# Reordered interleaving of head, gate, pool, branch and weight-keeping steps in the mixer phase, with split halves for the first two BA jobs

A Trainium2 kernel in Tile, reviewed for correctness before it was run.

## The reference

~~~python
import jax, jax.numpy as jnp
from jax import lax
import numpy as np
D_MODEL = 1024
BATCH = 1
SEQ = 1024
DEPTH = 1
N_META = 16
HGRN_HEAD_V = 128
HGRN_WIDTH = D_MODEL // 2
HGRN_HEADS = HGRN_WIDTH // HGRN_HEAD_V
HGRN_EXPAND = 128
HGRN_KDIM = HGRN_HEADS * HGRN_EXPAND
CHUNK = 64
POOL_WINDOWS = (2, 4, 8, 16)
POOL_GROUPS = len(POOL_WINDOWS)
POOL_WIDTH = D_MODEL // 2
POOL_GROUP_DIM = POOL_WIDTH // POOL_GROUPS
D_FF = 2816
CONV_WIDTH = 3
EPS = 1e-6
LOG_FLOOR = 1e-30
SPLITS = (HGRN_KDIM, HGRN_KDIM, HGRN_WIDTH, HGRN_WIDTH, POOL_WIDTH, D_MODEL, D_MODEL)
IN_COLS = sum(SPLITS)
kernel_name = "hybrid_hgrn2_pool_convffn_trunk"
def rmsnorm(x, gain):
    xf = x.astype(jnp.float32)
    y = xf * lax.rsqrt(jnp.mean(xf * xf, axis=-1, keepdims=True) + EPS)
    return (y * gain.astype(jnp.float32)).astype(x.dtype)
def _hgrn2_chunk_step(state, xs):
    q, k, v, lf = xs
    c = q.shape[2]
    b = jnp.cumsum(lf, axis=2)
    o_inter = jnp.einsum('bhtk,bhkv->bhtv', q * jnp.exp(b), state)
    diff = b[:, :, :, None, :] - b[:, :, None, :, :]
    causal = (jnp.arange(c)[:, None] >= jnp.arange(c)[None, :])[None, None, :, :, None]
    decay = jnp.where(causal, jnp.exp(jnp.where(causal, diff, 0.0)), 0.0)
    scores = jnp.einsum('bhtk,bhtsk,bhsk->bhts', q, decay, k)
    o_intra = jnp.einsum('bhts,bhsv->bhtv', scores, v)
    b_last = b[:, :, -1, :]
    k_dec = k * jnp.exp(b_last[:, :, None, :] - b)
    new_state = jnp.exp(b_last)[..., None] * state + jnp.einsum('bhsk,bhsv->bhkv', k_dec, v)
    return new_state, o_inter + o_intra
def hgrn2(q, f_logit, i, g, lb, out_gain):
    bsz, L, _ = q.shape
    lb = lb.astype(jnp.float32)
    fl = f_logit.astype(jnp.float32)
    f = lb + (1.0 - lb) * jax.nn.sigmoid(fl)
    log_f = jnp.log(jnp.maximum(f, LOG_FLOOR))
    k = (1.0 - lb) * jax.nn.sigmoid(-fl)
    pad = CHUNK - N_META
    def prep(t, d):
        t = jnp.pad(t.astype(jnp.float32), ((0, 0), (pad, 0), (0, 0)))
        n = t.shape[1] // CHUNK
        return t.reshape(bsz, n, CHUNK, HGRN_HEADS, d).transpose(1, 0, 3, 2, 4)
    xs = (prep(q, HGRN_EXPAND), prep(k, HGRN_EXPAND), prep(i, HGRN_HEAD_V), prep(log_f, HGRN_EXPAND))
    state0 = jnp.zeros((bsz, HGRN_HEADS, HGRN_EXPAND, HGRN_HEAD_V), jnp.float32)
    _, o = lax.scan(_hgrn2_chunk_step, state0, xs)
    o = o.transpose(1, 0, 3, 2, 4).reshape(bsz, -1, HGRN_HEADS, HGRN_HEAD_V)[:, pad:]
    o = o * lax.rsqrt(jnp.mean(o * o, axis=-1, keepdims=True) + EPS)
    o = o.reshape(bsz, L, HGRN_WIDTH) * out_gain.astype(jnp.float32)
    return o * jax.nn.sigmoid(g.astype(jnp.float32))
def multiscale_pool(v, proj, scale):
    bsz, L, _ = v.shape
    vg = v.astype(jnp.float32).reshape(bsz, L, POOL_GROUPS, POOL_GROUP_DIM)
    cs0 = jnp.pad(jnp.cumsum(vg, axis=1), ((0, 0), (1, 0), (0, 0), (0, 0)))
    t1 = jnp.arange(1, L + 1)
    outs = []
    for gi, w in enumerate(POOL_WINDOWS):
        hi = cs0[:, 1:, gi]
        lo = jnp.pad(cs0[:, :L + 1 - w, gi], ((0, 0), (w - 1, 0), (0, 0)))
        cnt = jnp.minimum(t1, w).astype(jnp.float32)[None, :, None]
        outs.append((hi - lo) / cnt - vg[:, :, gi])
    pooled = jnp.stack(outs, axis=2)
    y = jnp.einsum('blgc,gcd->blgd', pooled, proj.astype(jnp.float32))
    return y.reshape(bsz, L, POOL_WIDTH) * scale.astype(jnp.float32)
def causal_dwconv(x, w, b):
    L = x.shape[1]
    xp = jnp.pad(x, ((0, 0), (CONV_WIDTH - 1, 0), (0, 0)))
    y = b
    for j in range(CONV_WIDTH):
        y = y + xp[:, j:j + L] * w[j]
    return y
def setup_inputs(seed: int = 0) -> dict:
    key = jax.random.key(seed)
    ks = jax.random.split(key, 24)
    nrm = lambda k, shape, s: jax.random.normal(k, shape, jnp.float32) * s
    gain = lambda k, shape: 1.0 + nrm(k, shape, 0.05)
    return {
        "x": nrm(ks[0], (BATCH, SEQ, D_MODEL), 1.0),
        "meta_tokens": nrm(ks[1], (N_META, D_MODEL), 1.0),
        "mix_norm_pre": gain(ks[2], (DEPTH, D_MODEL)),
        "mix_norm_post": gain(ks[3], (DEPTH, D_MODEL)),
        "w_in": nrm(ks[4], (DEPTH, D_MODEL, IN_COLS), D_MODEL ** -0.5),
        "hgrn_lower_bounds": nrm(ks[5], (DEPTH, HGRN_KDIM), 0.5),
        "hgrn_out_norm": gain(ks[6], (DEPTH, HGRN_WIDTH)),
        "w_branch_hgrn": nrm(ks[7], (DEPTH, HGRN_WIDTH, D_MODEL), HGRN_WIDTH ** -0.5),
        "pool_proj": nrm(ks[8], (DEPTH, POOL_GROUPS, POOL_GROUP_DIM, POOL_GROUP_DIM), POOL_GROUP_DIM ** -0.5),
        "pool_scale": gain(ks[9], (DEPTH, POOL_WIDTH)),
        "w_branch_pool": nrm(ks[10], (DEPTH, POOL_WIDTH, D_MODEL), POOL_WIDTH ** -0.5),
        "w_out": nrm(ks[11], (DEPTH, D_MODEL, D_MODEL), D_MODEL ** -0.5),
        "ffn_norm_pre": gain(ks[12], (DEPTH, D_MODEL)),
        "ffn_norm_post": gain(ks[13], (DEPTH, D_MODEL)),
        "ffn_w_gate": nrm(ks[14], (DEPTH, D_MODEL, D_FF), D_MODEL ** -0.5),
        "ffn_w_up": nrm(ks[15], (DEPTH, D_MODEL, D_FF), D_MODEL ** -0.5),
        "ffn_conv_w": nrm(ks[16], (DEPTH, CONV_WIDTH, D_FF), CONV_WIDTH ** -0.5),
        "ffn_conv_b": nrm(ks[17], (DEPTH, D_FF), 0.02),
        "ffn_w_down": nrm(ks[18], (DEPTH, D_FF, D_MODEL), D_FF ** -0.5),
    }
def reference(x, meta_tokens, mix_norm_pre, mix_norm_post, w_in, hgrn_lower_bounds, hgrn_out_norm,
              w_branch_hgrn, pool_proj, pool_scale, w_branch_pool, w_out, ffn_norm_pre, ffn_norm_post,
              ffn_w_gate, ffn_w_up, ffn_conv_w, ffn_conv_b, ffn_w_down):
    bsz = x.shape[0]
    meta = jnp.broadcast_to(meta_tokens[None].astype(x.dtype), (bsz, N_META, D_MODEL))
    h = jnp.concatenate([meta, x], axis=1)
    gam = jax.nn.softmax(hgrn_lower_bounds.astype(jnp.float32), axis=0)
    lbs = jnp.clip(jnp.cumsum(gam, axis=0) - gam[0], 0.0, 1.0)
    cuts = list(np.cumsum(SPLITS)[:-1])
    for l in range(DEPTH):
        u = rmsnorm(h, mix_norm_pre[l])
        proj = u @ w_in[l]
        q, f_logit, i_in, g_out, v_pool, gate_a, gate_b = jnp.split(proj, cuts, axis=-1)
        a = hgrn2(q, f_logit, i_in, g_out, lbs[l], hgrn_out_norm[l])
        p = multiscale_pool(v_pool, pool_proj[l], pool_scale[l])
        z = (jax.nn.sigmoid(gate_a.astype(jnp.float32)) * (a @ w_branch_hgrn[l])
             + jax.nn.sigmoid(gate_b.astype(jnp.float32)) * (p @ w_branch_pool[l]))
        h = h + rmsnorm(z @ w_out[l], mix_norm_post[l])
        u = rmsnorm(h, ffn_norm_pre[l])
        gt = causal_dwconv(u @ ffn_w_gate[l], ffn_conv_w[l], ffn_conv_b[l])
        y = (jax.nn.gelu(gt, approximate=True) * (u @ ffn_w_up[l])) @ ffn_w_down[l]
        h = h + rmsnorm(y, ffn_norm_post[l])
    return h[:, N_META:]
_drawn_inputs = setup_inputs
def setup_inputs(seed=0):
    import zlib
    import numpy as np
    out = dict(_drawn_inputs(seed))
    spreads = {}
    factors = {'ffn_conv_b': 4.908}
    for name, (base, spread) in spreads.items():
        noise = np.random.default_rng([zlib.crc32(name.encode()), seed]).standard_normal(out[name].shape)
        drawn = base * np.exp(spread * noise) if base else spread * noise
        out[name] = __import__('jax').numpy.asarray(drawn.astype(out[name].dtype))
    for name, factor in factors.items():
        out[name] = (out[name] * factor).astype(out[name].dtype)
    return out
~~~

## The kernel before

This version passed the check below.

Parts that the change does not touch are left out, as marked.

~~~python
from contextlib import ExitStack, nullcontext
import concourse.bass as bass
import concourse.tile as tile
from concourse import mybir
from concourse.masks import make_identity
from concourse._compat import with_exitstack
F32 = mybir.dt.float32
F32R = mybir.dt.float32r
U8 = mybir.dt.uint8
AF = mybir.ActivationFunctionType
ALU = mybir.AluOpType
P = 128
D = 1024
SEQ = 1024
NM = 16
L = SEQ + NM
KD = D // P
HALO = 2
T0 = NM - HALO
TQ = L - T0
CW = TQ // 3
TILES = ((0, 1), (2, 3, 4), (5, 6, 7))
KS = (range(8), range(7, -1, -1), range(8))
LAST = 2
LATE_ON_POOL = tuple(HALO + i * P for i in (4, 5, 6))
SEAM = (("W", "W", "W", "W", "W", "W", "0.take", "1.take 0.add W 0.square m.join 0.norm 1.add 1.square 1.norm"),
        ("", "0.feat | W 1.load", "W 1.feat m.joined m.take", "W m.add m.square", "W m.norm", "W", "m.feat 2.take 2.add", "2.square 3.take 2.norm 3.add", "W 3.square 4.take 3.norm 4.add 4.square 4.norm"),
        ("2.load", "W 2.feat", "W", "3.feat W quarters", "4.feat W 4.sums 4.t2 4.neg", "W 4.t1 4.b22",
         "5.take 4.d3 5.add 4.t3", "5.square 6.take 5.norm 6.add 4.t4", ""))
SEAM4 = ("6.square 5.feat 7.take 6.norm 7.add", "7.square 5.sums 7.norm", "6.feat 5.t2 5.neg 6.sums", "", "7.feat 6.t2 6.neg 7.sums", "7.t2 5.t1 6.t1", "", "7.neg 7.t1 5.b22", "6.b22 5.d3 6.d3 7.b22", "5.t3 7.d3 6.t3 7.t3 5.t4 6.t4 7.t4")
HEADS = 4
NCH = 8
FF = 2816
KF = FF // P
POOL_WINDOWS = (2, 4, 8, 16)
EPS = 1e-6
LOG_FLOOR = 1e-30
KT = 6
HT = 514
HN = HT - HALO
HP = 528
HO = 16 - HALO
EARLY = 4
EARLY_G = 2
SUMS_AT = {5: (2,), 6: (2, 1), 8: (3,), 9: (1, 3), 10: (1, 4), 11: (4, 0), 12: (0, 0)}
FM_SLOTS = 26
LP = 1088
U0 = LP - L
NRAW = 3
ZA = 4
AHEAD = 3
ORDER = ("h0 h1 PVp0 PVq0 h0 PVr0 h1 PVs0 h0 PVp1 h1 PVq1 h0 PVr1 h1 PVs1 h0 sp0 PVp2 h1 PVq2 h0 sp1 PVr2 h1 PVs2 "
         "h0 PVp3 h1 PVq3 h0 sp2 PVr3 h1 PVs3 h0 Gp2 h1 h0 h2 Gq2 h1 sp3 Gr2 h0 h2 Gs2 h3 h1 Gp3 h0 h2 Gq3 h3 h1 "
         "Gr3 h2 PP0 h3 Gs3 h2 PP1 h3 PP2 h2 PP3 h3 BBa0 h2 BBb0 h3 BBa1 h2 BBb1 h3 BBa2 h2 BBb2 h3 w0 BBa3 h3 h2 "
         "BBb3 h3 w1 BBa4 h2 BBb4 h3 w4 BBa5 h2 BBb5 sa0 w4 BBa6 h3 BBb6 sa1 sa2 w4 BBa7 w5 BBb7 w5 sa3 BA0 w5 BA1 "
         "w5 BA2 w2 BA3 w3 BA4 BA5 BA6 BA7")
POOLED = ()
VLOAD = 8
TRUNC = False
CH_ALL = [(0, 348), (348, 346), (694, 346)]
CH_Q = [(0, CW), (CW, CW), (2 * CW, CW)]
@with_exitstack
def trunk_kernel(ctx: ExitStack, tc: tile.TileContext, x, meta_tokens, mix_norm_pre,
                 mix_norm_post, w_in, hgrn_lower_bounds, hgrn_out_norm, w_branch_hgrn,
                 pool_proj, pool_scale, w_branch_pool, w_out, ffn_norm_pre, ffn_norm_post,
                 ffn_w_gate, ffn_w_up, ffn_conv_w, ffn_conv_b, ffn_w_down, out):
    nc = tc.nc
    act, dve, pool_e, pe = nc.scalar, nc.vector, nc.gpsimd, nc.tensor
    cnt = [0]
    const = ctx.enter_context(tc.tile_pool(name="const", bufs=1))
    upool = ctx.enter_context(tc.tile_pool(name="upool", bufs=2))
    wst = ctx.enter_context(tc.tile_pool(name="wst", bufs=3))
    PSUM = bass.MemoryType.PSUM
    stage = {}
    def open_pool(key, bufs, space=bass.MemoryType.SB):
        stage[key] = ExitStack()
        cnt[0] += 1
        stage[key, "p"] = stage[key].enter_context(
            tc.tile_pool(name=f"{key}{cnt[0]}", bufs=bufs, space=space, reuse_waits="tile"))
    def close_pool(*keys):
        for key in keys:
            stage[key].close()
    dram = ctx.enter_context(tc.tile_pool(name="dram", bufs=1, space=bass.MemoryType.DRAM))
    def nm(s):
        cnt[0] += 1
        return f"{s}_{cnt[0]}"
    def slot(n, dtype=F32, name="s"):
        return stage["fm", "p"].tile([P, n], dtype, tag="fm", name=nm(name), padded_shape=[P, LP])
    def ubig(dtype, name, n=KD * LP):
        return upool.tile([P, n], dtype, tag="u", name=nm(name), padded_shape=[P, KD * LP])
    def bank(name="ps"):
        return stage["ps", "p"].tile([P, 512], F32, tag="ps", name=nm(name))
    def pair(name):
        return stage["pf", "p"].tile([P, 1024], F32, tag="pf", name=nm(name))
    def pair_banks(name="pt"):
        t = pair(name)
        return t[:, :512], t[:, 512:]
    def wraw_tile():
        return wst.tile([P, 1024], F32, tag="wraw", name=nm("wraw"), bufs=NRAW)
    def small(shape, name, tag, bufs=4):
        return sm.tile(shape, F32, tag=tag, name=nm(name), bufs=bufs)
    def rr(a):
        return a.bitcast(F32)
    open_pool("fm", FM_SLOTS)
    stage["sm"] = ExitStack()
    sm = stage["sm"].enter_context(tc.tile_pool(name="sm", bufs=4))
    open_pool("ps", 8, PSUM)
    eps_t = const.tile([P, 1], F32, name="eps_t")
    dve.memset(eps_t, EPS)
    act.activation(small([P, 1], "std", "ns"), eps_t, AF.Sqrt)
    ident = const.tile([P, P], F32, name="ident")
    make_identity(nc, ident)
    onesm = slot(P, name="onesm")
    pool_e.memset(onesm, 1.0 / P)
    onesr = const.tile([P, P], F32R, name="onesr")
    pool_e.tensor_copy(onesr, onesm)
    def gain_bc(src, name):
        t = slot(D, name=name)
        nc.sync.dma_start(t, src[0].partition_broadcast(P))
        return t
    def wsplit(src, n_k, n_c, eng=dve):
        raw = wst.tile([P, n_k * n_c], F32, tag="wraw", name=nm("wraw"), bufs=NRAW, padded_shape=[P, 1024])
        with tc.issue_after(stage["after"].ins) if "after" in stage else nullcontext():
            stage["load"] = nc.sync.dma_start(raw.rearrange("p (k c) -> p k c", k=n_k), src)
        hi = wst.tile([P, n_k * n_c], F32R, tag="whi", name=nm("whi"), padded_shape=[P, 1024])
        lo = wst.tile([P, n_k * n_c], F32R, tag="wlo", name=nm("wlo"), padded_shape=[P, 1024])
        act.copy(hi, raw)
        eng.tensor_tensor(lo, raw, rr(hi), ALU.subtract)
        return [(hi.rearrange("p (k c) -> p k c", k=n_k), lo.rearrange("p (k c) -> p k c", k=n_k))]
    def wsplit2(*srcs):
        raw, (hi, lo) = wraw_tile(), (wst.tile([P, 1024], F32R, tag=t, name=nm(t)) for t in ("whi", "wlo"))
        views = [[t[:, i * 512 : (i + 1) * 512].rearrange("p (k c) -> p k c", k=4) for t in (raw, hi, lo)] for i in range(2)]
        for (r, _, _), src in zip(views, srcs):
            stage["load"] = nc.sync.dma_start(r, src)
        act.copy(hi, raw)
        dve.tensor_tensor(lo, raw, rr(hi), ALU.subtract)
        return [(h, l) for _, h, l in views]
    class Loader:
        def __init__(self, srcs, get=wsplit, first=None):
            self.srcs, self.get, self.got, self.at = srcs, get, [], 0
            self.ahead(first)
        def ahead(self, n=None):
            while len(self.got) < min(len(self.srcs), self.at + (n or AHEAD)):
                self.got += self.get(*self.srcs[len(self.got)])
        def next(self):
            self.at += 1
            return self.got[self.at - 1]
    def wblock(w, k0, n_k, c0, n_c):
        return w[k0 * P : (k0 + n_k) * P, c0 : c0 + n_c].rearrange("(k p) c -> p k c", p=P)
    def mm3(ps, a, b, first, last):
        (ahi, alo), (bhi, blo) = a, b
        pe.matmul(ps, ahi, bhi, start=first, stop=False)
        pe.matmul(ps, ahi, blo, start=False, stop=False)
        pe.matmul(ps, alo, bhi, start=False, stop=last)
    def proj(*a, **k):
        for banks in proj_parts(*a, **k):
            pass
        return banks
    def proj_parts(w, col, n_k, xs, chunks, ws=None, name="pj", by_bank=0, cuts=()):
        if ws is None:
            ws, = wsplit(wblock(w, 0, n_k, col, P), n_k, P)
        whi, wlo = ws
        banks = [bank(name) for _ in chunks][::-1]
        for k in range(n_k - by_bank):
            if k in cuts:
                yield banks
            for (lo, n), ps in zip(chunks, banks):
                xhi, xlo = xs(k, lo, n)
                pe.matmul(ps[:, :n], whi[:, k, :], xhi, start=(k == 0), stop=False)
                pe.matmul(ps[:, :n], whi[:, k, :], xlo, start=False, stop=False)
            for (lo, n), ps in zip(chunks, banks):
                xhi, _ = xs(k, lo, n)
                pe.matmul(ps[:, :n], wlo[:, k, :], xhi, start=False, stop=(k == n_k - 1))
        for (lo, n), ps in zip(chunks, banks):
            for k in range(n_k - by_bank, n_k):
                mm3(ps[:, :n], (whi[:, k, :], wlo[:, k, :]), xs(k, lo, n), False, k == n_k - 1)
        yield banks
    class Strassen:
        ORDER = ("P1", "P2", "P6", "P5", "P3", "P7", "P4")
        MOVING = dict(P1="b11", P2="b21", P3="b22", P4="t4", P5="t1", P6="t2", P7="t3")
        SECOND = ("P3", "P5", "P7")
        def __init__(self, units, run, early, quarters, base, halo, put, whole):
            self.units, self.run, self.early, self.bq, self.base = units, run, early, quarters, base
            self.halo, self.put, self.whole = halo, put, whole
            self.raws, self.sums, self.p1s, self.halves = {}, {}, {}, {}
            self.seq = []
            for e in range(0, early, 2):
                self.seq += [(e, "P1"), (e + 1, "P1"), (e, "P2"), (e + 1, "P2")]
            for u in run:
                self.seq += [(u, p) for p in self.ORDER if u >= early or p not in ("P1", "P2")]
            self.got, self.at, self.kept, self.begun = [], 0, [], {}
        def ahead(self, n):
            while len(self.got) < min(len(self.seq), self.at + n):
                i = len(self.got)
                if i % 2 == 0 and i // 2 < len(self.kept):
                    parts_, tags = self.kept[i // 2]
                    both = [wst.tile([P, 1024], F32R, tag=t, name=nm(t), bufs=NRAW) for t in tags]
                    for t, src in zip(both, parts_):
                        self.loaded = nc.sync.dma_start(rr(t), src)
                    for j in range(2):
                        self.got.append([t[:, j * 512 : j * 512 + 512].rearrange("p (k c) -> p k c", k=4) for t in both])
                    continue
                if i % 2 == 0:
                    self.hi = wst.tile([P, 1024], F32R, tag="whi", name=nm("whi"))
                    self.lo = wst.tile([P, 1024], F32R, tag="wlo", name=nm("wlo"))
                hi, lo = (t[:, (i % 2) * 512 : (i % 2) * 512 + 512].rearrange("p (k c) -> p k c", k=4)
                          for t in (self.hi, self.lo))
                src = self.operand(*self.seq[i])
                act.copy(hi, src)
                (pool_e if 4 <= i < 2 * self.early else dve).tensor_tensor(lo, src, rr(hi), ALU.subtract)
                self.got.append((hi, lo))
        def load_first(self, u):
            w, c = self.units[u]
            t = wraw_tile()
            nc.sync.dma_start(t.rearrange("p (k c) -> p k c", k=KD), wblock(w, 0, KD, c, P))
            v = t.rearrange("p (k c) -> p k c", k=KD)
            self.raws[u, "first"] = (v[:, :4], v[:, 4:])
        def load_unit(self, u):
            if (u, "raw") in self.raws:
                return
            w, c = self.units[u]
# ... lines 222 to 365 left out
    WIN = w_in[0]
    CQ, CF, CI, CG, CV, CA, CB = 0, 512, 1024, 1536, 2048, 2560, 3584
# ... lines 368 to 386 left out
    NPR = 4 * KF + 3 * HEADS
# ... lines 388 to 393 left out
    par = const.tile([P, NPR], F32, name="par")
# ... lines 395 to 397 left out
    lb = const.tile([P, HEADS], F32, name="lb")
    oml = const.tile([P, HEADS], F32, name="oml")
    def params():
# ... lines 401 to 403 left out
        gam = const.tile([P, HEADS], F32, name="gam")
        gsum = const.tile([P, HEADS], F32, name="gsum")
# ... lines 406 to 417 left out
    def split_wi(raw):
        if len(wi) < 3:
            hi, lo = (wst.tile([P, 1024], F32R, tag=t, name=nm(t)) for t in ("whi", "wlo"))
# ... lines 421 to 464 left out
    vd = dram.tile([NCH, P, 512], F32, name="vscr")
    vmd = dram.tile([NM, 512], F32, name="vmscr")
# ... lines 467 to 469 left out
    LEVELS = (2, 4, 8, 16, 32, 64)
    SB = 32
    masks = {}
    mbase = const.tile([P, SB], U8, name="mbase")
# ... lines 474 to 483 left out
    for i, h in enumerate(l for l in LEVELS if l < SB):
# ... lines 485 to 492 left out
        masks[h] = const.tile([P, SB // 2], U8, name=f"mask{h}")
        pool_e.tensor_copy(masks[h], mt[:, : SB // 2])
    HF = NM + HN
# ... lines 496 to 508 left out
    fdr, kdr = (dram.tile([HEADS, P, NM + L], F32, name=n) for n in ("fscr", "kscr"))
    kbdr = dram.tile([HEADS, P, SEQ], F32, name="kbscr")
    qdr = dram.tile([HEADS, P, TQ], F32, name="qscr")
    sgd = dram.tile([EARLY_G, P, TQ], F32, name="gscr")
# ... lines 513 to 714 left out
    def post_pp(g, pp):
# ... lines 716 to 720 left out
        phi[g], plo[g] = a, b_
    sas, sbs, z = {}, {}, {}
    sd = dram.tile([2 * KD, P, TQ], F32, name="sscr")
    GUNITS = [(k, j) for j in range(2) for k in "FQ"] + [(k, j) for k in "AB" for j in range(KD // 2)]
    def ghalo(u):
        return NM if GUNITS[u][0] == "F" else HALO
    def put_gate(u, i, h, a, b, c=None):
        kind, j = GUNITS[u]
        m, n = 2 * j + i, ghalo(u) + HN
        at = slice(n, n + HN) if h else slice(0, n)
        g = slot(at.stop - at.start, name="sg")
        dve.tensor_tensor(g, a, b, ALU.add)
        if c is not None:
            dve.tensor_tensor(g, g, c, ALU.add)
        if kind == "F":
            put_f(m, h, g)
            return
        if kind == "Q":
            nc.sync.dma_start(qdr[m, :, at], g)
            return
        act.activation(g, g, AF.Sigmoid)
        act.dma_start(sd[m + (KD if kind == "B" else 0), :, at], g)
    def load_gate(d, b, m):
        d[m] = slot(TQ, name="sa")
# ... lines 745 to 754 left out
    jobs = []
    def job(kind, i):
        if kind == "G":
            return (wblock(WIN, 0, KD, CG + i * P, P), KD, u_q, CH_Q, lambda r: post_g(i, r))
        if kind == "PV":
            return (wblock(WIN, 0, KD, CV + i * P, P), KD, u_all, CH_ALL, lambda r: post_pv(i, r))
        if kind == "PP":
            return (pool_proj[0, i].rearrange("(k c) d -> c k d", k=1), 1,
                    lambda k, lo, n: (pin[i][0][:, lo : lo + n], pin[i][1][:, lo : lo + n]), CH_Q,
                    lambda r: post_pp(i, r))
        if kind == "BA":
            return (wblock(w_branch_hgrn[0], 0, HEADS, i * P, P), HEADS, a_x, CH_Q, lambda r: post_branch(sas, i, r))
        return (wblock(w_branch_pool[0], 0, HEADS, i * P, P), HEADS, p_x, CH_Q, lambda r: post_branch(sbs, i, r))
    UP0 = EARLY
    BEGUN = [(e, p) for es in ((0, 1), (2, 3, UP0)) for p in ("P1", "P2") for e in es]
    KEPT = BEGUN + [(u, p) for u in (0, UP0) for p in Strassen.ORDER[2:]]
    kept = [[dram.tile([P, 1024], F32, name=f"kept{t}{h}") for h in "hl"] for t in range(len(KEPT) // 2)]
    def keep(*what, lo=None):
        tiles_ = [wst.tile([P, 1024], F32R, tag="whi", name=nm("whi"))]
        tiles_.append(wst.tile([P, 1024], F32R, tag="wlo", name=nm("wlo")) if lo is None else lo)
# ... lines 775 to 794 left out
    def keep_first(u):
        raw = wst.tile([P, 1024], F32R, tag="wraw", name=nm("wraw"), bufs=NRAW)
# ... lines 797 to 799 left out
    def keep_unit(u, w):
# ... lines 801 to 809 left out
        ADD, SUB = ALU.add, ALU.subtract
# ... lines 811 to 844 left out
        a, b = (slice(d.start + o, d.stop + o) for o in (0, 512))
        (b11h, b11l), (b21h, b21l), (b12h, b12l), (b22h, b22l) = (
            [rr(u[:, 4 * i : 4 * i + 4, c]) for u in (uhi, ulo)] for i, c in ((0, a), (1, a), (0, b), (1, b)))
        if a.start in t12:
            t1, t2 = t12[a.start]
        else:
            t1, t2 = halves_tmp(d.stop - d.start)
            dve.tensor_tensor(t2, b12l, b11l, ALU.subtract)
            dve.tensor_tensor(t1, b12h, b11h, ALU.subtract)
            dve.tensor_tensor(t1, t1, t2, ALU.add)
            dve.tensor_tensor(t2, b22h, t1, ALU.subtract)
            dve.tensor_tensor(t2, t2, b22l, ALU.add)
            yield
        put("t1", t1, s_, dve, gq)
        put("t2", t2, d, dve, gq)
        dve.tensor_tensor(t1, t2, b11h, ALU.subtract)
        dve.tensor_tensor(t1, t1, b11l, ALU.subtract)
        dve.tensor_tensor(t2, b21h, t2, ALU.subtract)
        dve.tensor_tensor(t2, t2, b21l, ALU.add)
        yield
        put("t3", t1, s_, dve, gq)
        put("t4", t2, d, dve, gq)
        yield
    ds = [slice(0, NM)] + [slice(NM + i * P, NM + (i + 1) * P) for i in range(4)]
    gates = Strassen([(WIN, dict(F=CF, Q=CQ, A=CA, B=CB)[k] + 2 * P * j) for k, j in GUNITS], range(len(GUNITS)),
                     EARLY, gq, NM, ghalo, put_gate, lambda u, i: None)
    vb = [bank("pv") for _ in range(2)]
    E = mybir.EngineType
    with tc.manual_schedule(engines={E.Activation, E.DVE, E.PE}):
        warm(14)
        n0, n1 = (norm_steps(rows_in[i], P, g1) for i in range(2))
        next(n0)
        next(n0)
        un0 = next(n0)
        f0 = feature_steps(un0, P, uhi, ulo, vtiles[0][0])
        split_wi(raws[0])
        next(f0)
        next(f0)
        next(f0)
        next(n1)
        next(f0)
        next(n1)
        un1 = next(n1)
        v_mm(vb[0], vtiles[0][0], 0)
        v_mm(vb[0], vtiles[0][0], 1)
        split_wi(raws[1])
        f1 = feature_steps(un1, P, uhi, ulo, vtiles[1][0])
        next(f1)
        next(f1)
        split_wi(raws[2])
        next(f1)
        next(f1)
        split_wi(raws[3])
        for i, j in ((0, 1), (1, 0), (0, 2), (1, 1), (0, 3), (1, 2), (1, 3)):
            for k in (2 * j, 2 * j + 1):
                v_mm(vb[i], vtiles[i][0], k)
        v_norm(2)
        v_norm(3)
        for i in range(2):
            v_feat(2 + i)
            v_norm(4 + i)
        for i in range(2):
            v_out(vb[i], vtiles[i][0])
        for i in range(2, len(vtiles)):
            ps = bank("pv")
            for k in range(KD):
                v_mm(ps, vtiles[i][0], k)
            if i < 5:
                v_feat(i + 2)
            if i == 5:
                v_feat(7)
                v_feat(8)
            v_norm(i + 4)
            if i == 3:
                params()
            if i == 5:
                for q in ("t2", "t1", "t3", "t4"):
                    two_halves(gq, q, NM)
                sums = [gate_steps(d) for d in ds]
            if i == len(vtiles) - 1:
                with tc.issue_after(loaded_row[-1].ins):
                    gl = Loader([job("G", h)[:2] + (P,) for h in range(EARLY_G)])
            for j in SUMS_AT.get(i, ()):
                next(sums[j], None)
            v_out(ps, vtiles[i][0])
        gates.load_first(0)
        gates.load_first(1)
        gates.ahead(2)
        for h in range(EARLY_G):
            src, n_k, xs, chunks, post = job("G", h)
            r = proj(None, 0, n_k, xs, chunks, ws=gl.next(), name="pg", by_bank=2 * h)
            if h == EARLY_G - 1:
                post(r)
            for j in SUMS_AT.get(9 + 2 * h, ()):
                next(sums[j], None)
            if h < EARLY_G - 1:
                post(r)
            if h == 0:
                dve.tensor_tensor(vm_hl[:NM], vm_hl[:NM], vm_low[:NM], ALU.add)
                nc.sync.dma_start(vmd, vm_hl[:NM])
                gates.load_first(2)
                gates.ahead(4)
            for j in SUMS_AT.get(10 + 2 * h, ()):
                next(sums[j], None)
        close_pool("ps")
        open_pool("pf", 4, PSUM)
        gates.load_first(3)
        for e in range(0, EARLY, 2):
            p = gates.start_pair(e)
            for f in [f[i] for i in range(2) for f in p]:
                f()
                for j in SUMS_AT.get(13, ()) if e == 0 else ():
                    next(sums[j], None)
    gates.finish()
    close_pool("pf")
    open_pool("ps", 8, PSUM)
    jobs_ = [(k.rstrip("ap"), i) for k, i in order if k[0].isupper() and k[-1] not in "bqrs"]
    branch = [o_ for o_ in jobs_ if o_[0] in ("BA", "BB")]
    assert jobs_[-len(branch) :] == branch
    loader = Loader([job(*o_)[:2] + (P, eng("w%s%d" % o_)) for o_ in jobs_[: -len(branch)]]
                    + [tuple(job(*o_)[0] for o_ in branch[i - i % 2 : i - i % 2 + 2]) for i in range(len(branch))],
                    lambda *a: wsplit(*a) if len(a) == 4 else wsplit2(*a), first=1)
    def split_z(c, k):
        n = len(TILES[c]) * P
        a = HALO + TILES[c][0] * P
        zc = slot(2 * n + (2 * HALO if c == 0 else 0), F32R, "zc")
        zh, zl = zc[:, :n], zc[:, n : 2 * n]
        act.copy(zh, z[k][:, a : a + n])
        dve.tensor_tensor(zl, z[k][:, a : a + n], rr(zh), ALU.subtract)
        if c == 0:
            zm = zc[:, 2 * n :]
            act.copy(zm[:, :HALO], z[k][:, :HALO])
            dve.tensor_tensor(zm[:, HALO:], z[k][:, :HALO], rr(zm[:, :HALO]), ALU.subtract)
            return zh, zl, zm
        return zh, zl
    z0 = []
    gens, after, halves_of = {}, {}, {}
    with tc.manual_schedule(engines={E.PE}):
        for kind, i in order:
            if kind == "sp":
                pool_split(i)
                continue
            if kind == "w":
                keep_first(i) if i < EARLY else next(keeps[i - EARLY])
                continue
            if kind == "sa":
                ahl[i] = split(heads[i]["o"], "a")
                continue
            if kind == "h":
                if i not in gens:
                    gens[i] = head_steps(i)
                next(gens[i], None)
                if not loader.at and "after" in stage:
                    loader.ahead()
                continue
            kind, part = kind.rstrip("abpqrs"), kind[-1]
            src, n_k, xs, chunks, post = job(kind, i)
            if part in "qr":
                next(halves_of[kind, i])
                continue
            if part in "bs":
                banks = next(halves_of[kind, i])
                loader.ahead()
                pay()
                after[kind, i] = post(banks)
                continue
            if kind in ("BA", "BB"):
                load_gate(sas if kind == "BA" else sbs, kind == "BB", i)
            ws = loader.next()
            if (kind, i) == ("BA", KD - 1):
                z0 = [split_z(0, k) for k in range(ZA)]
            if part in "ap":
                halves_of[kind, i] = proj_parts(None, 0, n_k, xs, chunks, ws=ws, name="p" + kind.lower(),
                                                cuts=(n_k // 2,) if part == "a" else range(n_k // 4, n_k, n_k // 4))
                next(halves_of[kind, i])
                continue
            banks = proj(None, 0, n_k, xs, chunks, ws=ws, name="p" + kind.lower(),
                         by_bank=2 if (kind, i) == ("BA", KD - 1) else 0)
            loader.ahead()
            pay()
            after[kind, i] = post(banks)
            if kind == "BA":
                dve.tensor_tensor(sas[i], sas[i], sbs[i], ALU.add)
                z[i] = sas[i]
    if TRUNC:
        close_pool("ps", "sm", "fm")
        return
    hs = dram.tile([TQ, D], F32, name="hscr")
    close_pool("ps")
    open_pool("pf", 4, PSUM)
    fq, v1 = {}, None
    for name, names in (("v1", ("b11h", "b11l", "b21h", "b21l")), ("v2", ("b22h", "b22l", "t1h", "t1l"))):
        n, o = (HP, HO) if name == "v1" else (HN, 0)
        t = ubig(F32R, name)[:, : 16 * n].rearrange("p (i k t) -> p i k t", i=4, k=4)
        v1 = v1 or t
        fq.update({q: [t[:, i, :, o : o + (HT if o else HN)]] for i, q in enumerate(names)})
    def add_quarters(*names):
        for q in names:
            two_halves(fq, q, HALO)
        halo_sums(fq, slice(0, HALO))
    g2 = gain_bc(mix_norm_post, "g2")
    g3 = gain_bc(ffn_norm_pre, "g3")
    wlos = [dram.tile([P, D], F32, name=f"wlos{k}") for k in range(KD)]
    def wo_load(c, k):
        raw = wraw_tile()
        nc.sync.dma_start(raw, w_out[0][k * P : (k + 1) * P])
        hi, lo = (wst.tile([P, D], F32R, tag=t, name=nm(t)) for t in ("whi", "wlo"))
        if c:
            nc.sync.dma_start(rr(lo), wlos[k])
        return c, k, raw, hi, lo
    def wo_split(c, k, raw, hi, lo):
        act.copy(hi, raw)
        if c == 0:
            pool_e.tensor_tensor(lo, raw, rr(hi), ALU.subtract)
            pool_e.dma_start(wlos[k], rr(lo))
        return hi, lo
    class Mixer:
        def __init__(self):
            self.uses, self.loads, held = [], [], []
            for c in range(3):
                for k in KS[c]:
                    if k not in held:
                        self.loads.append((c, k))
                        held = (held + [k])[-AHEAD:]
                    self.uses.append(max(i for i, l in enumerate(self.loads) if l[1] == k))
            self.got, self.parts, self.at = [], {}, 0
            self.ahead()
            self.ready(2)
        def ahead(self):
            while len(self.got) < len(self.loads):
                if len({j for j in self.uses[self.at :] if j < len(self.got)}) == AHEAD:
                    break
                self.got.append(wo_load(*self.loads[len(self.got)]))
        def ready(self, n):
            for j in self.uses[self.at : self.at + n]:
                if j not in self.parts:
                    self.parts[j] = wo_split(*self.got[j])
        def next(self):
            self.at += 1
            return self.parts[self.uses[self.at - 1]]
    wo = Mixer()
    def load_res(t0):
        row = slot(D, name="row2")
        if t0 == 0:
            nc.sync.dma_start(row[:HALO], meta_tokens[T0:NM, :])
        else:
            nc.sync.dma_start(row, x[0, t0 - HALO : t0 - HALO + P, :])
        return row
    def t_tmp(n, name):
        return slot(n, name=nm(name))
    def to_quarters(un, t_at, n, pt, eng):
        for j in range(2):
            for i in range(4):
                k, c = 4 * j + i, j * 512 + i * n
                pe.transpose(pt[:, c : c + n], un[:n, k * P : (k + 1) * P], ident[:n, :n])
        pt = pt[:, : 8 * n] if n == P else pt.rearrange("p (j t) -> p j t", j=2)[:, :, : 4 * n]
        if t_at < HT:
            src = pt.rearrange("p (j k t) -> p j k t", j=2, k=4) if n == P else pt.rearrange("p j (k t) -> p j k t", k=4)
            hi, lo = (v1.rearrange("p (j h) k t -> p h j k t", h=2)[:, h, :, :, HO + t_at : HO + t_at + n] for h in range(2))
            act.copy(hi, src)
            dve.tensor_tensor(lo, src, rr(hi), ALU.subtract)
            return {}
        s_ = slice(t_at - HT, t_at - HT + n)
        d = slice(s_.start + HALO, s_.stop + HALO)
        t1, t2 = halves_tmp(n)
        both = slot(8 * n, name=nm("tt"))
        c12, c22 = (both[:, i * 4 * n : (i + 1) * 4 * n].rearrange("p (k t) -> p k t", k=4) for i in range(2))
        act.copy(both, pt)
        def sums():
            combine(dve, t1, c12, ALU.subtract, "b11", d)
            dve.tensor_tensor(t2, c22, t1, ALU.subtract)
        neg, t4 = lambda: negdiff(pool_e, t2, t2, "b21", d), lambda: put("t4", t2, d, pool_e if t_at < HT + P else dve)
        q1, q2 = lambda: put("t1", t1, s_, dve), lambda: put("b22", c22, s_, eng)
        d3, q3 = lambda: dve.tensor_tensor(c12, c22, c12, ALU.subtract), lambda: put("t3", c12, s_, dve)
        return dict(sums=sums, t2=lambda: put("t2", t2, d, dve), neg=neg, t1=q1, b22=q2, d3=d3, t3=q3, t4=t4)
    def combine(eng, dst, src, op, q, d):
        for h in "hl":
            for ks, t in parts(q + h, d, fq):
                eng.tensor_tensor(dst[:, ks], src[:, ks], rr(t), op)
            src = dst
    def negdiff(eng, dst, src, q, d):
        eng.tensor_tensor(dst, rr(fq[q + "h"][0][:, :, d]), src, ALU.subtract)
        eng.tensor_tensor(dst, rr(fq[q + "l"][0][:, :, d]), dst, ALU.add)
    rows, z_at = {}, {}
    zs = [(c, k) for c in range(3) for k in KS[c]]
    def next_z(n):
        for i in range(len(z_at), min(len(z_at) + n, len(zs))):
            z_at[i] = split_z(*zs[i])
    def mix_tile(c, at, w, x_, i):
        (whi, wlo), (zh, zl) = w, z_at[c * KD + at][:2]
        t = slice(i * P, (i + 1) * P)
        for j in range(2):
            n = slice(j * 512, (j + 1) * 512)
            mm3(x_[:, n], (zh[:, t], zl[:, t]), (whi[:, n], wlo[:, n]), at == 0, at == KD - 1)
    def mix_meta(at, w, x_):
        zm = z_at[at][2]
        for j in range(2):
            n = slice(j * 512, (j + 1) * 512)
            for m, w_ in ((2 * HALO, w[0]), (HALO, w[1]))[:: -1 if at else 1]:
                pe.matmul(x_[:m, n], zm[:, :m], w_[:, n], start=(at == 0 and m > HALO), stop=(at == KD - 1),
                          skip_group_check=True)
    class Row:
        def __init__(self, t0, n, x_):
            self.t0, self.n, self.x, self.todo = t0, n, x_, {}
        def join(self):
            both, self.low = slot(D, name="pmh"), slot(D, name="pml")
            act.copy(both[: 2 * HALO], self.x[: 2 * HALO])
            nc.sync.dma_start(self.low[:HALO], both[HALO : 2 * HALO])
            self.x = both
        def joined(self):
            dve.tensor_tensor(self.x[:HALO], self.x[:HALO], self.low[:HALO], ALU.add)
        def take(self):
            n = self.n
            self.m, self.ssq = slot(D, name="m1"), small([P, 1], "ssq2", "mq", 6)
            junk = t_tmp(D, "junk")
            dve.tensor_tensor(self.m[:n], self.x[:n], g2[:n], ALU.mult)
            act.activation(junk[:n], self.x[:n], AF.Square, accum_out=self.ssq[:n])
        def root(self, n, tag):
            self.std = small([P, 1], "std", tag + "s")
            act.activation(self.std[:n], self.ssq[:n], AF.Sqrt, bias=eps_t[:n], scale=1.0 / D)
        def scale(self, n, tag):
            rstd = small([P, 1], "rstd", tag + "r")
            dve.reciprocal(rstd[:n], self.std[:n])
            return rstd[:n]
        def add(self):
            m, n = self.m, self.n
            self.root(n, "m")
            dve.scalar_tensor_tensor(m[:n], m[:n], self.scale(n, "m"), rows.pop(self.t0)[:n], ALU.mult, ALU.add)
            nc.sync.dma_start(hs[self.t0 : self.t0 + n, :], m[:n])
        def square(self):
            n, self.ssq, self.un = self.n, small([P, 1], "ssq", "nq"), slot(D, name="un")
# ... lines 1176 to 1184 left out
    WD = ffn_w_down[0]
    KH = KF // 2
    ysum = [dram.tile([P, 7, 512], F32, name=f"ysum{k}") for k in range(KH)]
    wsum = [dram.tile([P, 4, 512], F32, name=f"wsum{k}") for k in range(KH)]
# ... lines 1189 to 1213 left out
    UNITS = ([(j, 0) for j in range(EARLY)] + [(j, 1) for j in range(EARLY)]
             + [(j, up) for j in range(EARLY, KF // 2) for up in range(2)])
    RUN = [u for e in range(EARLY) for u in (e, e + EARLY)] + list(range(2 * EARLY, len(UNITS)))
# ... lines 1217 to 1264 left out
    def load_ops(s_, k):
# ... lines 1266 to 1269 left out
        if s_ == 3:
            t = loads[s_, k] = wst.tile([P, 1024], F32, tag="wlo", name=nm("yw"))
# ... lines 1272 to 1276 left out
        else:
            y, w = wst.tile([P, 1024], F32, tag="whi", name=nm("yt")), wraw_tile()
# ... lines 1279 to 1305 left out
    R = {}
# ... lines 1307 to 1385 left out
    ssq4 = const.tile([P, 2, NCH], F32, name="ssq4")
    NT = NCH // 2
# ... lines 1388 to 1514 left out
_INS = ["x", "meta_tokens", "mix_norm_pre", "mix_norm_post", "w_in", "hgrn_lower_bounds", "hgrn_out_norm",
        "w_branch_hgrn", "pool_proj", "pool_scale", "w_branch_pool", "w_out", "ffn_norm_pre", "ffn_norm_post",
        "ffn_w_gate", "ffn_w_up", "ffn_conv_w", "ffn_conv_b", "ffn_w_down"]
_OUTS = [((1, SEQ, D), "float32")]
def kernel(**inputs):
# ... lines 1520 to 1526 left out
    for name in _INS:
        a = _np.ascontiguousarray(inputs[name])
        arrays[f"in_{name}_dram"] = a
        args.append(nc.dram_tensor(f"in_{name}_dram", a.shape, _mybir.dt.from_np(a.dtype), kind="ExternalInput").ap())
    for i, (shape, dtype) in enumerate(_OUTS):
        dt = _mybir.dt.from_np(_np.dtype(dtype))
        args.append(nc.dram_tensor(f"out_{i}_dram", shape, dt, kind="ExternalOutput").ap())
# ... lines 1534 to 1539 left out
~~~

## The change

The change rewrites the tail of `ORDER` so that the PE queue has independent matmuls to run while the last head steps and the splits of their results finish. `PP0` moves inside `G3`. Heads 2 and 3 are spread over more of the BB jobs. `BA0` and `BA1` become two-part jobs whose first halves (heads 0 and 1) run before `sa3`, and the second-half branch of the loop gains the gate-sum step that `BA` needs to form `z[i]`. The weight-keeping steps move later to fill the remaining gaps.

~~~diff
--- before.py
+++ after.py
@@ -49,12 +49,12 @@
 NRAW = 3
 ZA = 4
 AHEAD = 3
 ORDER = ("h0 h1 PVp0 PVq0 h0 PVr0 h1 PVs0 h0 PVp1 h1 PVq1 h0 PVr1 h1 PVs1 h0 sp0 PVp2 h1 PVq2 h0 sp1 PVr2 h1 PVs2 "
-         "h0 PVp3 h1 PVq3 h0 sp2 PVr3 h1 PVs3 h0 Gp2 h1 h0 h2 Gq2 h1 sp3 Gr2 h0 h2 Gs2 h3 h1 Gp3 h0 h2 Gq3 h3 h1 "
-         "Gr3 h2 PP0 h3 Gs3 h2 PP1 h3 PP2 h2 PP3 h3 BBa0 h2 BBb0 h3 BBa1 h2 BBb1 h3 BBa2 h2 BBb2 h3 w0 BBa3 h3 h2 "
-         "BBb3 h3 w1 BBa4 h2 BBb4 h3 w4 BBa5 h2 BBb5 sa0 w4 BBa6 h3 BBb6 sa1 sa2 w4 BBa7 w5 BBb7 w5 sa3 BA0 w5 BA1 "
-         "w5 BA2 w2 BA3 w3 BA4 BA5 BA6 BA7")
+         "h0 PVp3 h1 PVq3 h0 sp2 PVr3 h1 PVs3 h0 Gp2 h1 h0 h2 Gq2 h1 sp3 Gr2 h0 h2 Gs2 h3 h1 Gp3 h0 h2 Gq3 h3 PP0 "
+         "Gr3 h2 h1 Gs3 h3 PP1 h2 PP2 PP3 h3 BBa0 h2 BBb0 h3 BBa1 h2 BBb1 h3 BBa2 h2 BBb2 h3 BBa3 h2 h3 BBb3 h2 h3 "
+         "BBa4 w0 BBb4 h2 h3 BBa5 w1 BBb5 h3 BBa6 h2 sa0 BBb6 sa1 w4 BBa7 h3 w4 BBb7 sa2 BAa0 BAa1 sa3 w4 BAb0 w5 "
+         "BAb1 w5 BA2 w5 w2 BA3 w3 BA4 BA5 BA6 BA7")
 POOLED = ()
 VLOAD = 8
 TRUNC = False
 CH_ALL = [(0, 348), (348, 346), (694, 346)]
@@ -1006,8 +1006,11 @@
                 banks = next(halves_of[kind, i])
                 loader.ahead()
                 pay()
                 after[kind, i] = post(banks)
+                if kind == "BA":
+                    dve.tensor_tensor(sas[i], sas[i], sbs[i], ALU.add)
+                    z[i] = sas[i]
                 continue
             if kind in ("BA", "BB"):
                 load_gate(sas if kind == "BA" else sbs, kind == "BB", i)
             ws = loader.next()
~~~

## The check

The check is the build for the chip, then a run in the instruction-level simulator with its race detector on. The run must end, and the outputs must be finite and agree with the reference within bounds. The ways it can end:

A. it passes
B. a data race: two accesses to the same memory (SBUF, PSUM or DRAM) that nothing orders, a PSUM bank conflict among them
C. a semaphore race: a wait that different increments can meet, or an increment or clear that is not ordered with a wait and can change what the wait sees
D. deadlock or hang: instructions wait on each other for ever, whether the build finds the cycle, the simulator stops, or the run times out
E. NaN or inf turns up in an output or on the way
F. wrong values: finite, but they differ from the reference by more than the check allows
G. a read of memory that was never written or still holds another tile's data, or an access out of bounds
H. the build refuses the kernel: no space, an operand or instruction that the hardware rules do not allow, or a check of the builder such as low-precision accumulation
I. the chip stops the program with an error

## The review, before the run

**BA halves.** `BAa0` strips to kind `BA` with part `a`. `jobs_` strips only lowercase letters and drops tokens ending in `b`, so `BA0` and `BA1` each appear once. All `PP` jobs precede `BBa0`, so `jobs_[-len(branch) :] == branch` still holds. With `n_k=4` the cut is at 2. `BAa0` and `BAa1` therefore read heads 0 and 1, already split by `sa0` and `sa1`. `sa3` comes before `BAb0`, which reads heads 2 and 3. The added lines set `z[0]` and `z[1]` before `BA7` calls `split_z`. Safe.

**Loader.** After `BBb7`, `loader.ahead()` covers three more entries, rounded up to whole pairs, so BA0 to BA3 are present for the two `next()` calls. `BAb0` then asks for BA4 and BA5. That can make three `whi` tiles live (BA0/1, BA2/3, BA4/5) when a `w5` step wants one. The BA0/1 tile is released by `BAb1` on PE, and `BAb1` does not depend on `w5`. This is a wait, not a cycle.

**PSUM.** `BAa0` and `BAa1` hold 3+3 of the 8 banks and no head step runs between them and `BAb1`. `PP0` inside `G3` is also 3+3; the old order already had `PP0` there, before `Gs3`. Accumulation groups sit in separate banks. Safe.

**Head steps.** Counts before and after:
- h0: 12 and 12.
- h1: 12 and 12 (the last now sits just before `Gs3`).
- h2: 12 and 12.
- h3: 12 and 12, the last before `BBb7` and so before `sa3`.

`sa0`, `sa1` and `sa2` each follow the last step of their head.

**fm slots.** Around `BBa7 h3 w4`, eight `sbs`, two split heads and the rest of heads 2 and 3 are live against 26 slots. The old peak near `BBb7` looks similar. The head bodies are not shown, so a slot cycle cannot be fully excluded.

**Weight-keeping steps.** These run through `keep_first(i) if i < EARLY else next(keeps[i - EARLY])`.
- `w0` to `w3` appear once each in both orders.
- `w4` appears three times in both orders.
- `w5` appears four times before: after `BBa7`, `BBb7`, `BA0` and `BA1`.
- `w5` appears three times after: following `BAb0`, `BAb1` and `BA2`.

`next` has no default here, so the old fourth call must have reached a fourth yield.

The 3-against-4 split fits the data. `KEPT` gives unit 0 five products from `ORDER[2:]`, which makes three steps of at most two. `UP0` is 4, which `keep_first` never receives, yet `BEGUN` lists its P1 and P2. Unit 4 therefore needs seven products, which makes four steps of at most two. Dropping one step most likely leaves at least one unit-4 operand uncomputed, probably the single leftover one.

No visible line after the loop drains `keeps`. Later, `Strassen.ahead` loads whole `[P, 1024]` pairs from `self.kept` with `nc.sync.dma_start(rr(t), src)`, whatever was written. An unwritten half of a `kept` DRAM tile arrives as NaN in both `hi` and `lo`, goes into the FFN up-projection's matmuls for unit 4, and reaches `out`. The order of the DMAs is still tracked by Tile, so this would be missing data, not a race.

**Doubt.** The body of `keep_unit` is not shown. A trailing empty step, or a drain in a hidden part, would make the missing call harmless. If a whole `kept` tile is left unwritten, the failure may be reported as a read of unwritten memory instead.

The place that deserves least trust is the number of `w5` tokens in `ORDER`.

Chances: A 0.24, B 0.02, C 0.01, D 0.07, E 0.36, F 0.04, G 0.22, H 0.03, I 0.01.

Forecast: E

## The result

The version produced NaN or inf.

~~~text
NonfiniteError: kept9h_192 has 65536 nan elements, 50%
~~~

## The repair

A later version passed the same check. Against the failing version:

~~~diff
--- before.py
+++ after.py
@@ -46,20 +46,20 @@
 FM_SLOTS = 26
 LP = 1088
 U0 = LP - L
 NRAW = 3
 ZA = 4
 AHEAD = 3
 ORDER = ("h0 h1 PVp0 PVq0 h0 PVr0 h1 PVs0 h0 PVp1 h1 PVq1 h0 PVr1 h1 PVs1 h0 sp0 PVp2 h1 PVq2 h0 sp1 PVr2 h1 PVs2 "
          "h0 PVp3 h1 PVq3 h0 sp2 PVr3 h1 PVs3 h0 Gp2 h1 h0 h2 Gq2 h1 sp3 Gr2 h0 h2 Gs2 h3 h1 Gp3 h0 h2 Gq3 h3 PP0 "
          "Gr3 h2 h1 Gs3 h3 PP1 h2 PP2 PP3 h3 BBa0 h2 BBb0 h3 BBa1 h2 BBb1 h3 BBa2 h2 BBb2 h3 BBa3 h2 h3 BBb3 h2 h3 "
-         "BBa4 w0 BBb4 h2 h3 BBa5 w1 BBb5 h3 BBa6 h2 sa0 BBb6 sa1 w4 BBa7 h3 w4 BBb7 sa2 BAa0 BAa1 sa3 w4 BAb0 w5 "
-         "BAb1 w5 BA2 w5 w2 BA3 w3 BA4 BA5 BA6 BA7")
+         "BBa4 w0 BBb4 h2 h3 BBa5 w1 BBb5 h3 BBa6 h2 sa0 BBb6 sa1 w4 BBa7 h3 w4 BBb7 sa2 BAa0 w4 BAa1 sa3 w5 BAb0 "
+         "w5 BAb1 w5 BA2 w5 w2 BA3 w3 BA4 BA5 BA6 BA7")
 POOLED = ()
 VLOAD = 8
 TRUNC = False
 CH_ALL = [(0, 348), (348, 346), (694, 346)]
 CH_Q = [(0, CW), (CW, CW), (2 * CW, CW)]
 @with_exitstack
 def trunk_kernel(ctx: ExitStack, tc: tile.TileContext, x, meta_tokens, mix_norm_pre,
                  mix_norm_post, w_in, hgrn_lower_bounds, hgrn_out_norm, w_branch_hgrn,
                  pool_proj, pool_scale, w_branch_pool, w_out, ffn_norm_pre, ffn_norm_post,
~~~

## Why

The fault is the number of `w5` tokens in the new `ORDER`. The loop runs each one as `keep_first(i) if i < EARLY else next(keeps[i - EARLY])`. With `EARLY = 4`, `w5` advances `keeps[1]` by one yield.

The passing order held four `w5` tokens, after `BBa7`, `BBb7`, `BA0` and `BA1`. The failing order held three:

- `BAb0 w5`
- `BAb1 w5`
- `BA2 w5`

`next` has no default here. An exhausted generator would raise at build, so the old fourth call must have reached a fourth yield. With three calls, the code between the third and fourth yields never runs. Python reports nothing when a generator is abandoned. The run shows that no line left out drains it either.

The message fits this arithmetic.

- `BEGUN` has 4 entries for units 0 and 1, and 6 for units 2, 3 and `UP0`, which makes 10.
- `KEPT` adds five products each for units 0 and 4, giving 20 entries and 10 pairs of DRAM tiles, numbered 0 to 9.
- If tile t holds entries 2t and 2t+1, as `len(KEPT) // 2` tiles of two 512-column halves imply, tile 9 holds entries 18 and 19. These are products P7 and P4 of unit 4.
- A `[P, 1024]` tile has 131072 elements. The reported 65536 NaN, 50%, equal 128 × 512, which is one operand.

So the step that was lost left one of two operands in the `hi` tile of the last pair unwritten. Memory that was never written holds NaN in the simulator. `Strassen.ahead` loads whole tiles with `nc.sync.dma_start(rr(t), src)`, so the missing half is read along with the written one.

The repair edits only `ORDER`. `sa3 w4 BAb0 w5` becomes `sa3 w5 BAb0 w5`, and the following `BAb1 w5` and `BA2 w5` remain, so there are four `w5` again. That restores the write. It is a cure and does not merely silence the check: the operand is computed and stored before the tiles are loaded.

The same edit moves the third `w4` from after `sa3` to between `BAa0` and `BAa1`. There are three `w4` in the passing, failing and repaired orders, so this move supplies no missing step. No run changed the `w5` count alone. The lines added under `if kind == "BA":` are unchanged by the repair and have nothing to do with the fault. Nor do the head steps, which number 12 per head in the passing and failing orders.

Some points are not settled. The body of `keep_unit` is left out, so it is an inference that the lost operand is P4, the last in the list. The message names only the `hi` tile. That the matching `lo` half was also missing is likely but not shown. The message does not say which instruction was running when the check fired.

## On a chip

Yes, by the code: the DMA would load a half tile of DRAM scratch that this kernel never wrote, and matmuls for unit 4 would use whatever bytes lay there. The build accepted the kernel and the code raises no error of its own, so the likely result is silently wrong output. This was not run on a chip, and nothing shown says what that scratch would hold.

## The review in hindsight

The review named the cause and the letter. The step that decided it was counting each `w` token in both orders and finding four `w5` before and three after. It then used the missing default of `next` to show that the old fourth call reached a fourth yield, and left open whether that step did any work. Its estimate that seven products in steps of two leave a single operand for the last step agrees with the 50% in the message.

It stopped short of locating the tile. Listing `KEPT` would have pointed to entries 18 and 19, and so to `kept9`, before any run, on the assumption that the steps take the operands in that order. It followed the NaN on to `out`, while the tool stopped at the scratch tile.

There is one small slip. The paragraph under The change says that `PP0` moves inside `G3`, while the review itself notes that it was already there. The change only moves it earlier, from after `Gr3` to before it.

## What to carry to other kernels

When a schedule string drives generators through `next`, count every token per generator before and after a reordering. A missing call raises no error and drops the work before the next yield. Check whether anything drains the generators after the loop, and follow what the last step writes to the place that loads it as a whole. In a NaN report, compare the element count with the tile's size: an exact half pointed here to one missing operand of a pair.
